# A change to a kernel

A Trainium2 kernel in raw Bass. Each change is traced through the code before it is run; then its result is given, and at the end why.

## The inputs

From the reference program:

~~~python
D_MODEL = 1024
BATCH = 1
SEQ = 256
DEPTH = 1
NSA_WIDTH = D_MODEL // 2
POOL_WIDTH = D_MODEL // 4
SGU_WIDTH = D_MODEL // 4
MIX_WIDTH = NSA_WIDTH + POOL_WIDTH + SGU_WIDTH
NSA_HEADS = 8
NSA_KV_GROUPS = 2
HEADS_PER_GROUP = NSA_HEADS // NSA_KV_GROUPS
HEAD_DIM = NSA_WIDTH // NSA_HEADS
KV_WIDTH = NSA_KV_GROUPS * HEAD_DIM
GATE_WIDTH = NSA_HEADS * 3
CMP_STRIDE = 16
CMP_LEN = 2 * CMP_STRIDE
CMP_HIDDEN = 2 * HEAD_DIM
SEL_BLOCK = 64
SEL_TOPK = 16
N_LOCAL_SEL = 2
SEL_RATIO = SEL_BLOCK // CMP_STRIDE
SEL_AGG = (1.0, 2.0, 2.0, 2.0, 1.0)
FORCE_SCORE = 1e9
WINDOW = 512
Q_BLOCK = 128
REL_BUCKETS = 32
REL_MAX_DIST = 1024
POOL_WINDOWS = (2, 4, 8, 16)
POOL_GROUPS = len(POOL_WINDOWS)
POOL_CH = POOL_WIDTH // POOL_GROUPS
SGU_GROUPS = 4
SGU_CH = SGU_WIDTH // SGU_GROUPS
SGU_CHUNK = 128
IN_WIDTHS = (NSA_WIDTH, KV_WIDTH, KV_WIDTH, KV_WIDTH, KV_WIDTH, KV_WIDTH, KV_WIDTH,
             GATE_WIDTH, POOL_WIDTH, SGU_WIDTH, SGU_WIDTH)
MEM_LEN = 256
def setup_inputs(seed=0):
    out = dict(first_inputs(seed))
    for name, value in second_inputs(seed + 1).items():
        if name != "x":
            out[name + "_2"] = value
    return out
def setup_inputs(seed=0):
    import zlib
    import numpy as np
    out = dict(_drawn_inputs(seed))
    spreads = {}
    factors = {'cmp_b1': 8.0,
     'cmp_b2': 8.0,
     'sgu_norm_b': 8.0,
     'conv_b': 6.794,
     'norm_mix_2': 5.807,
     'gdn_norm_2': 8.0,
     'dsa_q_norm_2': 8.0,
     'dsa_k_norm_2': 8.0,
     'conv_dw_b_2': 8.0,
     'conv_ln_g_2': 64.0,
     'conv_ln_b_2': 43.938,
     'norm_mem_2': 8.0,
     'norm_cross_2': 8.0,
     'xa_q_norm_2': 8.0,
     'xa_k_norm_2': 8.0,
     'norm_mlp_2': 15.185}
    for name, (base, spread) in spreads.items():
        noise = np.random.default_rng([zlib.crc32(name.encode()), seed]).standard_normal(out[name].shape)
        drawn = base * np.exp(spread * noise) if base else spread * noise
        out[name] = __import__('jax').numpy.asarray(drawn.astype(out[name].dtype))
    for name, factor in factors.items():
        out[name] = (out[name] * factor).astype(out[name].dtype)
    return out
~~~

## The kernel

This version passes the check below. Parts that the changes do not touch are left out, as marked.

~~~python
from contextlib import ExitStack
import numpy as np
import concourse.bass as bass
from concourse import mybir
F32 = mybir.dt.float32
F32R = mybir.dt.float32r
ALU = mybir.AluOpType
ACT = mybir.ActivationFunctionType
AX = mybir.AxisListType.X
P = 128
SEQ = 256
TT = SEQ // P
D = 1024
KD = D // P
EPS = 1e-6
MASKED = -1e30
LARGEST = 3.4e38
HEADS = 8
GROUPS = 2
HG = HEADS // GROUPS
HEAD_ORDER = tuple(g * HG + i for i in range(HG) for g in range(GROUPS))
DK = 64
CMP_STRIDE = 16
CMP_LEN = 32
NCMP = SEQ // CMP_STRIDE - 1
# ... lines 26 to 29 left out
POOL_WINDOWS = (2, 4, 8, 16)
REL_BUCKETS = 32
# ... lines 32 to 37 stand in the diff
DSA_HEADS = 4
DSA_TOPK = 64
# ... lines 40 to 44 left out
def t5_bucket(dist):
# ... lines 46 to 48 left out
    scale = np.float32(np.log(REL_MAX_DIST / exact))
# ... lines 50 to 52 left out
    at, out = 0, {}
# ... lines 54 to 57 left out
PAR, NPAR = columns([
# ... lines 59 to 61 left out
    ("conv_w", FFN_PAIRS * 6), ("conv_b", FFN_PAIRS * 2), ("gdn_conv", 48), ("a_log", 1), ("dt_bias", 1),
    ("gdn_norm", 1), ("w_qb", 512), ("w_qi", 512), ("w_kvb", 128), ("dq_norm", 1), ("dk_norm", 1),
    ("conv_dw", 2 * CONV_TAPS), ("dw_b", 2), ("ln_g", 2), ("ln_b", 2), ("xq_norm", 1), ("xk_norm", 1),
# ... lines 65 to 73 stand in the diff
EPS_VALUES = [EPS, 64 * EPS, P * EPS, 0, 0, 0, 0, 0]
GAIN = {n: i for i, n in enumerate(["mix", "memkv", "mem", "ffn", "mix2", "mem2", "cross", "mlp"])}
def shape_constants():
    c = np.zeros((P, NCON), np.float32)
    def put(name, a):
        lo, hi = CON[name]
        c[:a.shape[0], lo:hi] = a.reshape(a.shape[0], hi - lo)
    i = np.arange(P)
    row, col = i[:, None], i[None, :]
    same = row // CHUNK == col // CHUNK
    r64, c64 = row % CHUNK, np.arange(CHUNK)[None, :]
    put("ident", np.eye(P))
    put("neg_half", np.full((P, 8), -0.5))
# ... lines 87 to 103 stand in the diff
    counts = np.zeros((P, 2, SEQ), np.float32)
# ... lines 105 to 112 stand in the diff
    h = np.zeros((REL_BUCKETS + 1, DIST_COLS), np.float32)
    h[np.where(dist < 0, REL_BUCKETS, t5_bucket(dist)), np.arange(DIST_COLS)] = 1
# ... lines 115 to 136 left out
NORMED = [(n, t, half) for n in ("mix", "memkv", "mem", "mem2", "ffn", "mix2", "cross", "mlp") for t in range(TT)
# ... lines 138 to 140 left out
def plan():
    tiles = []
# ... lines 143 to 150 left out
    tiles.extend((n,) for n in ("q0", "q1", "bias_row", "kcvc", "kskw", "vsvw", "gates_parts", "pool", "gates", "u"))
# ... lines 152 to 155 left out
        tiles.extend(("cmp_s", t, g) for g in range(GROUPS))
# ... lines 157 to 172 left out
    tiles.extend((n,) for n in ("ug0", "ug1", "cq", "ck", "ab_parts", "dq", "dqi", "dk", "abw", "ab"))
# ... lines 174 to 183 left out
    tiles.extend((n, t) for n in ("gu", "gw") for t in range(TT))
# ... lines 185 to 193 left out
            tiles.extend(("row_all", "xk", i) for i in range(2))
# ... lines 195 to 214 left out
    for j in range(MLP_UNITS + MLP_LAG):
        if j < MLP_UNITS:
            units.append(("m1", j))
# ... lines 218 to 224 stand in the diff
    return tiles, units, fills
def block_kernel(nc, a, out):
    ctx = ExitStack()
    with ctx:
# ... lines 229 to 234 left out
        with nc.sbuf_tensor("x_normed", [P, TT, D], F32) as xn:
# ... lines 236 to 239 left out
        par = sb("par", [P, NPAR])
# ... lines 241 to 246 left out
        with nc.sbuf_tensor("arena", [P, ARENA], F32) as arena:
# ... lines 248 to 254 left out
        def parc(name):
            return par[:, PAR[name][0]:PAR[name][1]]
        def conc(name):
            return con[:, CON[name][0]:CON[name][1]]
        def cut(at, *shape):
            n = int(np.prod(shape))
            assert at + n <= ARENA
            v = arena[:, at:at + n]
            if len(shape) == 1:
                return v
            names = "abcd"[:len(shape)]
            return v.rearrange(f"p ({' '.join(names)}) -> p {' '.join(names)}", **dict(zip(names, shape)))
# ... lines 267 to 272 left out
        def eps_col(v):
            k = CON["eps"][0] + EPS_VALUES.index(v)
            return con[:, k:k + 1]
        ident = conc("ident")
        gains = parc("gains").rearrange("p (s k) -> p s k", k=KD)
        tiles, units, fills = plan()
# ... lines 279 to 281 left out
        tile_full = sem("tile_full")
        tile_read = [sem(f"tile_read{b}") for b in range(NB)]
        acc_full = sem("acc_full")
        acc_read = sem("acc_read")
        unit_loaded = [sem(f"unit_loaded{s}") for s in range(RING)]
        unit_spent = sem("unit_spent")
        def bank(name):
            return banks[TILE[name] % NB]
        def full(name):
            return tile_full, TILE[name] + 1
        def drained(name):
            return tile_read[TILE[name] % NB], TILE[name] // NB + 1
        def reader(name):
            return tile_read[TILE[name] % NB]
        def acc(name):
            return accs[FILL[name] % 4]
        def acc_filled(name):
            return acc_full, FILL[name] + 1
        def acc_drained(name):
            return acc_read, FILL[name] + 1
# ... lines 302 to 353 left out
        rstd_ready = sem("rstd_ready")
# ... lines 355 to 357 left out
        normed = sem("x_normed_ready")
# ... lines 359 to 401 left out
        softplus_ln = sem("softplus_ln_ready")
        decay_sum = sem("decay_summed")
        decay_exp = sem("decay_exps_ready")
        rows_ready = sem("gate_rows_ready")
# ... lines 406 to 422 left out
        qT = cut(0, 4, SEQ)
        toeplitz = cut(1024, HEADS, SEQ)
        pairs = cut(3072, 2, GROUPS, SEQ)
# ... lines 426 to 505 left out
        dsq = cut(2432, 2, SEQ)
        dsk = cut(2944, SEQ)
        w_idx = cut(3968, TT, 4)
        gate_parts = cut(15872, SEQ)
        ab_parts = cut(11840, SEQ)
# ... lines 511 to 524 left out
        gate_rows = cut(15424, 4, SEQ)
        row_tmp = cut(17472, 2, SEQ)
        gate_cols = cut(18496, TT, 4, GDN_HEADS)
# ... lines 528 to 533 stand in the diff
        xv = post_gain[:, :].rearrange("p (s n) -> p s n", s=TT)
        bke, kdec, bv, u_n, wT = [[cut(1024 * i + 512 * t, GDN_HEADS, P) for t in range(TT)] for i in range(5, 10)]
        pair_of = [cut(512 * t, GDN_HEADS, 2, CHUNK) for t in range(TT)]
        qkT = [cut(3200 + 256 * t, GDN_HEADS, CHUNK) for t in range(TT)]
        invT = [cut(2048 + 512 * t, GDN_HEADS, P) for t in range(TT)]
        gamma = [cut(9728 + 256 * t, GDN_HEADS, CHUNK) for t in range(TT)]
        step_s = [[cut(8192 + 512 * n + 256 * t, GDN_HEADS, CHUNK) for t in range(TT)] for n in range(2)]
        l2_sq = xn[:, :, :].rearrange("p t d -> p (t d)").rearrange("p (h t) -> p h t", h=8)
        oT = cut(2048, GDN_HEADS, SEQ)
        o_sq = cut(0, GDN_HEADS, SEQ)
# ... lines 544 to 551 left out
        low_half = [cut(2048 + 512 * i, 2, SEQ) for i in range(2)]
        relu2_s = [cut_split(16448 + 1024 * i, 2, 2, SEQ) for i in range(3)]
# ... lines 554 to 560 stand in the diff
            squared.remove(((post, 1), 0))
            squared.insert(squared.index(((stage, 0), 0)), ((post, 1), 0))
        SQUARED = {n: i + 1 for i, n in enumerate(squared)}
# ... lines 564 to 567 left out
        def stat(name, j=0):
            c = 2 * STATI[name] + j
            return stats[:, c:c + 1]
# ... lines 571 to 601 left out
        def cols(w, lo, n):
            return w[:, :, lo:lo + n]
        def rows(w, i, n=2):
            return w.rearrange("(k p) c -> p k c", p=P)[:, n * i:n * i + n, :]
        def source(u):
# ... lines 607 to 617 left out
            kind, i = u
# ... lines 619 to 673 left out
            def link(ins):
                chain[0] += 1
                ins.then_inc(pool_chain, 1)
                pool.wait_ge(pool_chain, chain[0])
# ... lines 678 to 760 left out
                pool.tensor_copy(pair_of[t][:, :, 1, :], conc("block_eye").unsqueeze(1).broadcast_to([P, GDN_HEADS, CHUNK])
                                 ).then_inc(first_eye, 1)
# ... lines 763 to 792 left out
        def _(act):
            chain = [0]
            def link(ins):
                chain[0] += 1
                ins.then_inc(act_chain, 1)
                act.wait_ge(act_chain, chain[0])
# ... lines 799 to 806 left out
            def drain(name, dst, src, func=ACT.Copy, **kw):
                act.wait_ge(*full(name))
                return act.activation(dst, src, func, **kw)
# ... lines 810 to 841 left out
            act.dma_start(xn[:, :, :], a["mem"].rearrange("(t p) d -> p t d", p=P)).then_inc(mem_in, 16)
            act.wait_ge(*drained(("kcvc",)))
            for g in range(GROUPS):
                src = kcvcT[DK * g:DK * g + DK]
                act.dma_start(pairs[0:DK, :, g, :], src).then_inc(shifted_in, 16)
                act.dma_start(pairs[DK:P, :, g, 0:SEQ - 1], src[:, :, 1:SEQ]).then_inc(shifted_in, 16)
            high_parts(upto("pool"))
            drain(("kskw",), keysT, halves(("kskw",))).then_inc(reader(("kskw",)), 1)
            high_parts(upto("u"))
            drain(("vsvw",), values.rearrange("p j t d -> p t j d"),
                  bank(("vsvw",))[:, :].rearrange("p (t j d) -> p t j d", t=TT, j=2)).then_inc(reader(("vsvw",)), 1)
            drain(("gates_parts",), gate_parts, bank(("gates_parts",))[:, 0:SEQ]).then_inc(reader(("gates_parts",)), 1)
            high_parts(upto("v"))
            drain(("gates",), gates.rearrange("p t h b -> p t (h b)"),
                  bank(("gates",))[:, 0:48].rearrange("p (t n) -> p t n", t=TT), ACT.Sigmoid).then_inc(reader(("gates",)), 1)
            act.wait_ge(mem_in, 16)
# ... lines 858 to 866 stand in the diff
                  ).then_inc(reader(("cmp_parts",)), 1)
            high_rows("memkv")
# ... lines 869 to 874 left out
            drain(("v",), v_g, halves(("v",)), ACT.Gelu_apprx_tanh).then_inc(reader(("v",)), 1)
            high_parts(upto(("mk", 1)))
            def head_exps(t, first, end):
                for n in range(first, end):
                    h = HEAD_ORDER[n]
                    act.wait_ge(first_max, HEADS * t + n + 1)
                    act.wait_ge(*acc_drained(("s", t, h)))
                    for j in range(2):
                        ins = act.activation(probs[t][h][:, j, :], probs[t][h][:, j, :], ACT.Exp, scale=-1.0,
                                             bias=soft[:, t, 0, h, j + 1:j + 2], accum_out=soft[:, t, 1, h, j + 1:j + 2])
# ... lines 885 to 960 left out
            for hp in range(2):
# ... lines 962 to 964 left out
                for t in range(TT):
                    act.wait_ge(neg_max, TT + 2 * hp + t + 1)
                    for j in range(2):
                        h = 2 * hp + j
                        ins = act.activation(mprobs[t][:, h, :], bank(("ms", t, hp))[:, SEQ * j:SEQ * j + SEQ], ACT.Exp,
                                             bias=msoft[:, t, 0, h:h + 1], accum_out=msoft[:, t, 1, h:h + 1])
# ... lines 971 to 993 left out
            def last_tap(j):
                if j >= 3:
                    act.wait_ge(gated, j - 2)
                for g in range(2):
                    act.wait_ge(*drained(("up_half", j, g)))
                    ins = act.activation(conv[j % 3][:, g, :], up_sum[j % 2][:, g, :], ACT.Identity,
                                         scale=cw[:, j, g, 2:3], bias=cb[:, j, g:g + 1])
# ... lines 1001 to 1034 left out
            drain(("ug1",), gate_s, halves(("ug1",)), ACT.Sigmoid).then_inc(reader(("ug1",)), 1)
            high_parts(upto("ck"))
            drain(("cq",), cqT, halves(("cq",))).then_inc(reader(("cq",)), 1)
            high_parts(upto(("qkv", 0)))
            drain(("ck",), ckvT, bank(("ck",))[:, 0:SEQ])
            act.activation(kidxT, bank(("ck",))[:, SEQ:512], ACT.Copy).then_inc(reader(("ck",)), 1)
            high_parts(upto(("qkv", 1)))
            drain(("ab_parts",), ab_parts, bank(("ab_parts",))[:, 0:SEQ]).then_inc(reader(("ab_parts",)), 1)
            drain(("dq",), dqT, halves(("dq",))).then_inc(reader(("dq",)), 1)
            drain(("dqi",), dqiT, halves(("dqi",))).then_inc(reader(("dqi",)), 1)
            drain(("dk",), dkT, bank(("dk",))[:, 0:SEQ])
            act.activation(dv, bank(("dk",))[:, SEQ:SEQ + P].rearrange("p (t d) -> p t d", t=TT), ACT.Copy
# ... lines 1047 to 1061 stand in the diff
            for i in range(2):
                act.wait_ge(*drained(("xk", i)))
                act.activation(xk_sq[:, 2 * i:2 * i + 2, :], xkT[:, 2 * i:2 * i + 2, :], ACT.Square)
            gconv = parc("gdn_conv").rearrange("p (c w) -> p c w", w=4)
            def gdn_last_tap(i):
                name = ("qkv", i)
                act.wait_ge(*full(name))
                for c in range(2):
                    ins = act.activation(qkv[:, 2 * i + c, :], bank(name)[:, SEQ * c:SEQ * c + SEQ], ACT.Copy,
                                         scale=gconv[:, 2 * i + c, 3:4])
# ... lines 1072 to 1077 left out
            for t in range(TT):
                for par in range(2):
                    f = ("il", 2 * t + par)
                    n = P * (t + 1)
                    act.wait_ge(*acc_filled(f))
# ... lines 1083 to 1094 stand in the diff
                high_parts(upto(("qkv", i)) + 2)
                if i == 5:
# ... lines 1097 to 1099 left out
                if i == 1:
                    for n in range(2):
# ... lines 1102 to 1111 stand in the diff
                    for c in range(0, 8, 2):
                        ins = act.activation(l2_sq[:, c:c + 2, :], qkv[:, c:c + 2, :], ACT.Square)
                    ins.then_inc(row_squares, 1)
            gdn_silu(5)
            drain(("z", 0), zT[:, 0:2, :], halves(("z", 0)), ACT.Silu).then_inc(reader(("z", 0)), 1)
            drain(("z", 1), zT[:, 2:4, :], halves(("z", 1)), ACT.Silu).then_inc(reader(("z", 1)), 1)
            high_parts(upto(("out2", MIX_ORDER[0])))
            act.wait_ge(*acc_drained(("ln_mean", 0)))
            act.activation(conv_sq, conv_y, ACT.Square).then_inc(conv_sq_ready, 1)
            name = ("ln_var",)
            drain(name, conv_sq[:, 0, :], bank(name)[:, 0:SEQ], ACT.Sqrt, scale=1.0 / SEQ, bias=eps_col(EPS)
# ... lines 1123 to 1130 left out
            def sparse_exps(t):
                for par in range(2):
                    act.wait_ge(d_max, 2 * t + par + 1)
                    act.wait_ge(*acc_drained(("dl", 2 * t + par)))
                    for j in range(2):
                        h = 2 * j + par
                        ins = act.activation(dprobs[t][:, h, :], dprobs[t][:, h, :], ACT.Exp, scale=-1.0,
                                             bias=dsoft[:, t, 0, h:h + 1],
# ... lines 1139 to 1164 left out
            for c in range(2):
                ins = act.activation(mixT[:, 6 + c, :], conv_y[:, c, :], ACT.Silu, scale=parc("ln_g")[:, c:c + 1],
                                     bias=parc("ln_b")[:, c:c + 1])
# ... lines 1168 to 1243 left out
        def _(dve):
            chain = [0]
            def link(ins):
                chain[0] += 1
                ins.then_inc(dve_chain, 1)
                dve.wait_ge(dve_chain, chain[0])
# ... lines 1250 to 1259 left out
            def summed(name):
                dve.wait_ge(squares, SQUARED[name, 1])
                dve.scalar_tensor_tensor(out=stat(name), in0=stat(name), scalar=D * EPS, in1=stat(name, 1), op0=ALU.add,
                                         op1=ALU.add).then_inc(sums_ready, 1)
# ... lines 1264 to 1335 left out
            def score_heads(t, first, end):
                n = P * (t + 1)
                for h in HEAD_ORDER[first:end]:
# ... lines 1339 to 1346 left out
                    ins.then_inc(acc_read, 1)
            def compressed_scores(t):
                for g in range(GROUPS):
# ... lines 1350 to 1352 left out
                    dve.tensor_tensor(cmp_p[:, t, hs, 0:NCMP],
                                      bank(name)[:, 0:HG * NCMP].rearrange("p (h c) -> p h c", h=HG),
                                      cmp_bias[:, t, hs, :], ALU.add).then_inc(reader(name), 1)
                dve.wait_ge(*drained(("cmp_s", t, 0)))
                dve.wait_ge(*drained(("cmp_s", t, 1)))
                link(dve.tensor_reduce(soft[:, t, 0, :, 0], cmp_p[:, t, :, 0:NCMP], AX, ALU.max))
                link(dve.tensor_scalar(soft[:, t, 0, :, 0], soft[:, t, 0, :, 0], MASKED / 2, -1.0, ALU.max, ALU.mult))
                dve.tensor_tensor(cmp_p[:, t, :, 0:NCMP], cmp_p[:, t, :, 0:NCMP],
                                  soft[:, t, 0, :, 0:1].broadcast_to([P, HEADS, NCMP]), ALU.add).then_inc(neg_max, 1)
# ... lines 1362 to 1367 stand in the diff
                    low_rows("memkv", t, half)
            low_parts(upto(("mk", 0)))
            score_heads(1, 0, 4)
            for t in range(TT):
                dve.wait_ge(*drained(("v",)))
                link(dve.bn_stats(v_moments[:, t, :], v_g[:, t, :]))
                dve.bn_aggr(stats[:, 2 * STATI[("sgu", t)]:2 * STATI[("sgu", t)] + 2], v_moments[:, t, :]).then_inc(sgu_stat, 1)
# ... lines 1375 to 1575 left out
            def conv_taps(first, end):
                y = conv_y[:, 0, :]
                for w in range(first, min(end, CONV_TAPS)):
                    src = y_pad[:, 0, w:w + SEQ]
# ... lines 1580 to 1596 left out
            def gdn_taps(i):
                name = ("qkv", i)
                dve.wait_ge(tap3, i + 1)
                for s in (1, 2, 3):
                    for c in range(2):
                        o = qkv[:, 2 * i + c, s:SEQ]
                        ins = dve.scalar_tensor_tensor(out=o, in0=bank(name)[:, SEQ * c:SEQ * c + SEQ - s],
                                                       scalar=gconv[:, 2 * i + c, 3 - s:4 - s], in1=o, op0=ALU.mult,
                                                       op1=ALU.add)
# ... lines 1606 to 1629 stand in the diff
            for t in range(TT):
                for par in range(2):
                    dve.wait_ge(*acc_drained(("il", 2 * t + par)))
# ... lines 1633 to 1653 left out
            def row_inverse(tag):
                roots = ROOTS[tag][2]
# ... lines 1656 to 1691 left out
            dve.wait_ge(*acc_filled(f))
# ... lines 1693 to 1695 left out
            ins.then_inc(acc_read, 1)
# ... lines 1697 to 1703 left out
                return bank(name)[:, 0:SEQ].rearrange("p (h i) -> p h i", h=GDN_HEADS)
            for kind in ("kk", "qk"):
# ... lines 1706 to 1712 stand in the diff
            def keys_by_token(t):
                f = ("kA", t)
                dve.wait_ge(*drained(("cols",)))
                dve.wait_ge(*acc_filled(f))
                dve.tensor_tensor(bke[t], acc_heads(f), col(t, 1), ALU.mult)
                dve.tensor_tensor(kdec[t], acc_heads(f), col(t, 2), ALU.mult).then_inc(acc_read, 1)
            def values_by_token(t):
                f = ("vA", t)
                dve.wait_ge(*acc_filled(f))
                dve.tensor_tensor(bv[t], acc_heads(f), col(t, 0), ALU.mult).then_inc(acc_read, 1)
            def conv_scaled():
                dve.wait_ge(*drained(("ln_var",)))
                link(dve.reciprocal(conv_sq[:, 0, :], conv_sq[:, 0, :]))
                dve.tensor_tensor(conv_y, conv_y, conv_sq[:, 0:1, :].broadcast_to([P, 2, SEQ]), ALU.mult).then_inc(conv_norm, 1)
# ... lines 1727 to 1759 left out
            signs = conc("signs").rearrange("p (l i) -> p l i", l=LEVELS)
# ... lines 1761 to 1852 left out
            scale_tile("cross", 0)
            turned_tile("cross", 0)
# ... lines 1855 to 1857 left out
            scale_tile("cross", 1)
            turned_tile("cross", 1)
# ... lines 1860 to 1863 left out
                dve.tensor_scalar(xq_root[:, hp], acc(("xq_sums", hp))[:, 0:4].rearrange("p (t j) -> p t j", t=TT),
                                  P * EPS, None, ALU.add).then_inc(acc_read, 1)
# ... lines 1866 to 1945 left out
        def _(pe):
            def open_tile(name):
                i = TILE[name]
                if i >= NB:
                    pe.wait_ge(tile_read[i % NB], i // NB)
                return banks[i % NB]
# ... lines 1952 to 1974 left out
            def summed(lo, n):
                return conc("sum_parts")[:, lo:lo + n]
# ... lines 1977 to 2157 left out
            def head_rows(h):
                return slice(DK * (h // HG), DK * (h // HG) + DK)
# ... lines 2160 to 2186 left out
            def compress_out():
# ... lines 2188 to 2193 left out
                for j in range(4):
                    for g in range(GROUPS):
                        ins = pe.matmul(ps[32 * j:32 * j + NCMP, 64 + DK * g:64 + DK * g + DK],
                                        cmp_hT[:, 1, NCMP * g:NCMP * g + NCMP], w2[:, 1, :], start=True, stop=True)
# ... lines 2198 to 2209 stand in the diff
                        score_pair(0, i)
            def within_v(step):
# ... lines 2212 to 2427 left out
            ins.then_inc(tile_full, 1)
# ... lines 2429 to 2439 stand in the diff
                pe.wait_ge(acc_read, FILL[f] - 3)
                return acc(f)
            pe.wait_ge(*drained(("dqi",)))
            for t in range(TT):
                for par in range(2):
# ... lines 2445 to 2450 left out
                    ins.then_inc(acc_full, 1)
            split_pair(("qkv", 1), "mix2")
            def pick_row(p, n=P):
# ... lines 2454 to 2488 stand in the diff
            def sum_rows(ps, row, group, squared, start=False, stop=False):
                return pe.matmul(ps[32 * group:32 * group + 32, 0:SEQ], row, squared, start=start, stop=stop)
            def row_col(i):
# ... lines 2492 to 2522 stand in the diff
            ps = open_acc(("ln_mean", 0))
            for c in range(2):
                ins = pe.matmul(ps[:, 0:SEQ], conc("ones"), conv_y[:, c, :], start=(c == 0), stop=(c == 1))
            ins.then_inc(acc_full, 1)
            qT2, kT2, vT2 = qkv[:, 0:4, :], qkv[:, 4:8, :], qkv[:, 8:12, :]
            pe.wait_ge(*acc_drained(("row_l", 3)))
# ... lines 2529 to 2552 left out
            def sparse_probs(t):
                pe.wait_ge(d_weighed, t + 1)
                for par in range(2):
# ... lines 2556 to 2560 left out
                    ins.then_inc(acc_full, 1)
            def sparse_mixed():
                ps = open_tile(("do",))
                pe.wait_ge(*acc_drained(("dpT", 3)))
# ... lines 2565 to 2570 left out
            def four(name, lhs, rhs):
                ps = open_tile(name)
# ... lines 2573 to 2578 stand in the diff
            key_products("qk", qT2)
            by_token("kA", kT2)
# ... lines 2581 to 2643 left out
            for n in range(NCHUNK):
# ... lines 2645 to 2667 left out
                if n:
                    for h in range(GDN_HEADS):
                        pe.matmul(ps[:, CHUNK * h:CHUNK * h + CHUNK], state[(n - 1) % 2][:, h, :],
                                  qeT[:, h, CHUNK * n:CHUNK * n + CHUNK], start=(h == 0), stop=False)
                for h in range(GDN_HEADS):
                    ins = pe.matmul(ps[:, CHUNK * h:CHUNK * h + CHUNK], v_new[r, h, :], qkT[t][r, h, :],
# ... lines 2674 to 2698 stand in the diff
                             lambda n, p, kk, t: act_s["out2"][p][:, 2 * pair[n] + kk, P * t:P * t + P],
                             lambda n: low_there(("mix", "out2", pair[n])), lambda: rows_T("cross", 0))
# ... lines 2701 to 2706 left out
                    ins = token_tile_of_pair(ps, "cross", ("xq", 0), t, c)
# ... lines 2708 to 2821 left out
    both = {}
# ... lines 2823 to 2885 left out
~~~

## The check

Each version is built for the chip and then run in the instruction-level simulator with its race detector on. The run must end, and the outputs must be finite and agree with the reference within bounds. A version can fail by a data race, a semaphore race, a deadlock, NaN or inf, wrong values, a read of memory that it has not written, or a refusal by the build. The simulator fills memory that was never written with NaN and refuses most reads of bytes that still belong to an earlier tile.

## Change 1, to the kernel above

~~~diff
--- before.py
+++ after.py
@@ -32,6 +32,7 @@
 REL_MAX_DIST = 1024
 DIST_COLS = 2 * SEQ
 GDN_HEADS = 4
+GATES = 64
 CHUNK = 64
 NCHUNK = SEQ // CHUNK
 LEVELS = 6
@@ -65,9 +66,9 @@
 ])
 CON, NCON = columns([
     ("ident", 128), ("neg_half", 8), ("eps", 8), ("root_scale", 1), ("root_bias", 1), ("pick_col", 64),
-    ("signs", LEVELS * CHUNK), ("block_eye", CHUNK), ("later", CHUNK), ("neg_pick", 4), ("half_col", 32), ("block_ones", 128),
+    ("signs", LEVELS * CHUNK), ("block_eye", CHUNK), ("later", CHUNK), ("neg_pick", 4), ("half_col", 34), ("block_ones", 128),
     ("ones", 128), ("inv_count", 512), ("chunk_keep", SEQ),
-    ("sum_parts", 32),
+    ("sum_parts", 40),
 ])
 CON_FIRST = CON["root_bias"][1]
 PAR_FIRST = PAR["gains"][1]
@@ -87,17 +88,19 @@
     put("eps", np.tile(np.array(EPS_VALUES, np.float32), (P, 1)))
     c[:, CON["pick_col"][0] + 32] = 1
     kind, group = i % 32, i // 32
-    sparse = (kind == 3) | (kind == 4)
-    put("root_scale", np.where(kind == 0, P, np.where(kind == 2, 1 / P, np.where(sparse & (group == 2), 1 / 64, 1)))[:, None])
-    put("root_bias", np.where(kind == 0, P * EPS, np.where(sparse & (group < 2), 64 * EPS, EPS))[:, None])
-    put("half_col", (np.arange(32)[None, :] == 3 + row // 64).astype(np.float32))
+    queries = (kind < 2) & (group < 2)
+    cross = ((kind == 2) | (kind == 7)) & (group % 2 == 1)
+    sparse = (kind > 2) & (kind < 7)
+    put("root_scale", np.where(queries, P, np.where(cross, 1 / P, np.where(sparse & (group == 2), 1 / 64, 1)))[:, None])
+    put("root_bias", np.where(queries, P * EPS, np.where(sparse & (group == 0), 64 * EPS, EPS))[:, None])
+    put("half_col", (np.arange(34)[None, :] == 5 + row // 64).astype(np.float32))
     put("signs", np.stack([
         (r64 == c64).astype(np.float32)
         - ((r64 // (2 * n) == c64 // (2 * n)) & (r64 % (2 * n) >= n) & (c64 % (2 * n) < n))
         for n in (2 ** level for level in range(LEVELS))], 1))
     put("block_eye", (r64 == c64).astype(np.float32))
     put("later", np.where(c64 >= r64, 0, MASKED))
-    put("neg_pick", -(row == np.arange(4)[None, :]).astype(np.float32))
+    put("neg_pick", -(row % 32 == np.arange(4)[None, :]).astype(np.float32))
     put("block_ones", same.astype(np.float32))
     put("ones", np.ones((P, P)))
     t = np.arange(SEQ)
@@ -105,8 +108,8 @@
     for g, w in enumerate(POOL_WINDOWS):
         counts[64 * (g % 2):64 * (g % 2) + 64, g // 2] = np.float32(1) / np.minimum(t + 1, w).astype(np.float32)
     put("inv_count", counts)
-    put("chunk_keep", np.tile((t % CHUNK != 0).astype(np.float32), (4, 1)))
-    put("sum_parts", np.tile(np.eye(32), (4, 1)))
+    put("chunk_keep", np.tile((t % CHUNK != 0).astype(np.float32), (GATES, 1)))
+    put("sum_parts", np.tile(np.eye(32), (4, 2))[:, 0:40])
     return c
 def bucket_one_hots():
     dist = np.arange(DIST_COLS) - (SEQ - 1)
@@ -218,7 +221,7 @@
         if j >= MLP_LAG:
             units.append(("m2", j - MLP_LAG))
     fills = [("s", t, h) for t in range(TT) for h in HEAD_ORDER]
-    pairs = ("o", "xq_sums", "ga", "row_d", "kA", "vA")
+    pairs = ("o", "xq_sums", "row_d", "kA", "vA")
     for product in ("mv", "o", "out", "wo", "down", "il", "ga", "row_l", "row_d", "ln_mean", "kA", "dl", "vA", "dpT", "out2",
                     "xq_sums", "xwo", "m2"):
         fills += [(product, i) for i in range(1 if product == "ln_mean" else 2 if product in pairs else 4)]
@@ -528,6 +531,8 @@
         state = [cut(at, GDN_HEADS, P) for at in (18528, 512)]
         v_new = cut(19040, GDN_HEADS, P)
         a_rate = cut(19552, 1)
+        gate_par = cut(19554, 2)
+        head_params = par[0:4, PAR["a_log"][0]:PAR["dt_bias"][1]]
         kbT = cut(20480, GDN_HEADS, SEQ)
         qeT = cut(21504, GDN_HEADS, SEQ)
         exp_decay = hT[:, 0:GDN_HEADS, :]
@@ -554,7 +559,7 @@
         xk_sq = mixT[:, 0:4, :]
         root_rows = cut(17984, 2, SEQ)
         ROOTS = {"all": (conc("root_scale"), conc("root_bias"), root_rows[:, 0, :]),
-                 "o": (1.0 / P, eps_col(EPS), root_rows[:, 1, :])}
+                 "o": (1.0 / P, eps_col(EPS)[0:64], root_rows[0:64, 1, :])}
         STATI = {n: i for i, n in enumerate(STATS)}
         squared = [(n, j) for n in STATS if n[0] != "sgu" for j in range(2 if n in SUMMED else 1)]
         for post, stage in BY_TILE[:3]:
@@ -858,9 +863,8 @@
             for t in range(TT):
                 square(("memkv", t), xn[:, t, :])
             drain(("pool",), pool_a[:, :, 16:272], halves(("pool",))).then_inc(reader(("pool",)), 1)
-            for t in range(TT):
-                act.wait_ge(rstd_ready, STATI[("memkv", t)] + 1)
-                act.activation(xn[:, t, :], xn[:, t, :], ACT.Copy, scale=stat(("memkv", t))).then_inc(normed, 1)
+            act.wait_ge(rstd_ready, STATI[("memkv", 0)] + 1)
+            act.activation(xn[:, 0, :], xn[:, 0, :], ACT.Copy, scale=stat(("memkv", 0))).then_inc(normed, 1)
             drain(("u",), uT, halves(("u",)), ACT.Gelu_apprx_tanh).then_inc(reader(("u",)), 1)
             high_parts(upto(("mk", 0)))
             drain(("cmp_parts",), cmp_parts, bank(("cmp_parts",))[:, 0:2 * P].rearrange("p (v d) -> p v d", v=2)
@@ -1047,15 +1051,17 @@
                            ).then_inc(reader(("dk",)), 1)
             name = ("abw",)
             drain(name, w_idx, bank(name)[:, 0:8].rearrange("p (t n) -> p t n", t=TT), ACT.Copy, scale=1.0 / 16
-                  ).then_inc(reader(name), 1)
+                  )
+            act.activation(gate_par[0:GATES, :], bank(name)[0:GATES, 8:10], ACT.Copy).then_inc(reader(name), 1)
             act.wait_ge(rows_cleared, 1)
-            drain(("ab",), row_tmp[0:4, 0, :], bank(("ab",))[0:4, 0:SEQ], ACT.Identity, bias=parc("dt_bias")[0:4, :])
-            act.activation(gate_rows[0:4, 0, :], bank(("ab",))[0:4, SEQ:512], ACT.Sigmoid).then_inc(reader(("ab",)), 1)
+            act.wait_ge(*drained(name))
+            drain(("ab",), row_tmp[0:GATES, 0, :], bank(("ab",))[0:GATES, 0:SEQ], ACT.Identity, bias=gate_par[0:GATES, 1:2])
+            act.activation(gate_rows[0:GATES, 0, :], bank(("ab",))[0:GATES, SEQ:512], ACT.Sigmoid).then_inc(reader(("ab",)), 1)
             act.wait_ge(*drained(("ab",)))
-            link(act.activation(row_tmp[0:4, 1, :], row_tmp[0:4, 0, :], ACT.Abs))
-            link(act.activation(row_tmp[0:4, 1, :], row_tmp[0:4, 1, :], ACT.Exp, scale=-1.0))
-            act.activation(a_rate[0:4, :], parc("a_log")[0:4, :], ACT.Exp)
-            act.activation(row_tmp[0:4, 1, :], row_tmp[0:4, 1, :], ACT.Ln, bias=1.0).then_inc(softplus_ln, 1)
+            link(act.activation(row_tmp[0:GATES, 1, :], row_tmp[0:GATES, 0, :], ACT.Abs))
+            link(act.activation(row_tmp[0:GATES, 1, :], row_tmp[0:GATES, 1, :], ACT.Exp, scale=-1.0))
+            act.activation(a_rate[0:GATES, :], gate_par[0:GATES, 0:1], ACT.Exp)
+            act.activation(row_tmp[0:GATES, 1, :], row_tmp[0:GATES, 1, :], ACT.Ln, bias=1.0).then_inc(softplus_ln, 1)
             act.wait_ge(*drained(("dk",)))
             act.activation(dsq, dqT, ACT.Square)
             act.activation(dsk, dkT, ACT.Square)
@@ -1083,12 +1089,12 @@
                     act.activation(relu_l[t][par], acc(f)[:, 0:2 * n].rearrange("p (j s) -> p j s", j=2), ACT.Relu
                                    ).then_inc(acc_read, 1)
             act.wait_ge(decay_sum, 1)
-            link(act.activation(row_tmp[0:4, 0, :], gate_rows[0:4, 3, :], ACT.Exp))
-            act.activation(gate_rows[0:4, 2, :], gate_rows[0:4, 2, :], ACT.Exp).then_inc(decay_exp, 1)
+            link(act.activation(row_tmp[0:GATES, 0, :], gate_rows[0:GATES, 3, :], ACT.Exp))
+            act.activation(gate_rows[0:GATES, 2, :], gate_rows[0:GATES, 2, :], ACT.Exp).then_inc(decay_exp, 1)
             def row_root(tag):
                 scale, bias, roots = ROOTS[tag]
                 name = ("row_sum", tag)
-                drain(name, roots, bank(name)[:, 0:SEQ], ACT.Sqrt, scale=scale, bias=bias).then_inc(reader(name), 1)
+                drain(name, roots, bank(name)[0:roots.shape[0], 0:SEQ], ACT.Sqrt, scale=scale, bias=bias).then_inc(reader(name), 1)
             for i in range(1, 6):
                 if i == 1:
                     gdn_last_tap(1)
@@ -1102,10 +1108,11 @@
                         drain(("dr", n), exp_decay[:, 2 * n:2 * n + 2, :], halves(("dr", n)), ACT.Exp
                               ).then_inc(reader(("dr", n)), 1)
                     for t in range(TT):
-                        f = ("ga", t)
-                        act.wait_ge(*acc_filled(f))
-                        act.activation(gamma[t], acc(f)[:, 0:SEQ].rearrange("p (h i) -> p h i", h=GDN_HEADS),
-                                       ACT.Exp).then_inc(acc_read, 1)
+                        for g in range(2):
+                            f = ("ga", 2 * t + g)
+                            act.wait_ge(*acc_filled(f))
+                            act.activation(gamma[t][:, 2 * g:2 * g + 2, :], acc(f)[:, 0:P].rearrange("p (h i) -> p h i", h=2),
+                                           ACT.Exp).then_inc(acc_read, 1)
                 gdn_silu(i - 1)
                 if i == 4:
                     act.wait_ge(silu_done, 4)
@@ -1362,6 +1369,9 @@
             score_heads(0, 0, 4)
             low_parts(upto("v"))
             score_heads(0, 4, HEADS)
+            dve.wait_ge(rstd_ready, STATI[("memkv", 1)] + 1)
+            dve.wait_ge(normed, NORMED.index(("memkv", 0, 0)) + 1)
+            dve.tensor_scalar(xn[:, 1, :], xn[:, 1, :], stat(("memkv", 1)), None, ALU.mult).then_inc(normed, 1)
             drain_norm("memkv")
             for t in range(TT):
                 for half in range(2):
@@ -1606,24 +1616,25 @@
                     if s < 3:
                         link(ins)
                 ins.then_inc(reader(name), 1)
-            u_row, ln_row = row_tmp[0:4, 0, :], row_tmp[0:4, 1, :]
-            dec, last_less = gate_rows[0:4, 3, :], gate_rows[0:4, 2, :]
+            u_row, ln_row = row_tmp[0:GATES, 0, :], row_tmp[0:GATES, 1, :]
+            dec, last_less = gate_rows[0:GATES, 3, :], gate_rows[0:GATES, 2, :]
             dve.wait_ge(softplus_ln, 1)
             link(dve.scalar_tensor_tensor(out=ln_row, in0=u_row, scalar=0.0, in1=ln_row, op0=ALU.max, op1=ALU.add))
-            link(dve.tensor_scalar(ln_row, ln_row, a_rate[0:4, :], -1.0, ALU.mult, ALU.mult))
-            link(dve.tensor_tensor_scan(dec, conc("chunk_keep")[0:4, :], ln_row, 0.0, ALU.mult, ALU.add))
+            link(dve.tensor_scalar(ln_row, ln_row, a_rate[0:GATES, :], -1.0, ALU.mult, ALU.mult))
+            link(dve.tensor_tensor_scan(dec, conc("chunk_keep")[0:GATES, :], ln_row, 0.0, ALU.mult, ALU.add))
             def by_chunk(v):
                 return v.rearrange("p (n i) -> p n i", n=NCHUNK)
-            dve.tensor_tensor(by_chunk(last_less), by_chunk(dec)[:, :, CHUNK - 1:CHUNK].broadcast_to([4, NCHUNK, CHUNK]),
+            dve.tensor_tensor(by_chunk(last_less), by_chunk(dec)[:, :, CHUNK - 1:CHUNK].broadcast_to([GATES, NCHUNK, CHUNK]),
                               by_chunk(dec), ALU.subtract).then_inc(decay_sum, 1)
             gdn_taps(0)
             low_parts(upto(("qkv", 2)))
             dve.wait_ge(decay_exp, 1)
-            dve.tensor_tensor(gate_rows[0:4, 1, :], gate_rows[0:4, 0, :], u_row, ALU.mult).then_inc(rows_ready, 1)
+            dve.tensor_tensor(gate_rows[0:GATES, 1, :], gate_rows[0:GATES, 0, :], u_row, ALU.mult).then_inc(rows_ready, 1)
             gdn_taps(1)
             conv_taps(27, CONV_TAPS)
             dve.wait_ge(*full(("cols",)))
-            dve.tensor_copy(gate_cols, bank(("cols",))[:, 0:32].rearrange("p (t k h) -> p t k h", t=TT, k=4)
+            dve.tensor_copy(gate_cols.rearrange("p t k (g c) -> p (t k) g c", g=2),
+                            bank(("cols",))[:, :].rearrange("p (n g c) -> p n g c", n=4 * TT, g=2)[:, :, :, 0:2]
                             ).then_inc(reader(("cols",)), 1)
             low_parts(upto(("qkv", 3)))
             dve.wait_ge(*drained(("abw",)))
@@ -1706,7 +1717,7 @@
                 for t in range(TT):
                     name = (kind, t)
                     dve.wait_ge(*full(name))
-                    dve.wait_ge(*acc_drained(("ga", t)))
+                    dve.wait_ge(*acc_drained(("ga", 2 * t + 1)))
                     dve.tensor_tensor(pair_of[t][:, :, 0, :] if kind == "kk" else qkT[t], blocks_of(name), gamma[t], ALU.mult
                                       ).then_inc(reader(name), 1)
             topk_rounds(1, 2)
@@ -2198,12 +2209,13 @@
                 ins.then_inc(tile_full, 1)
             def compressed_heads(t):
                 pe.wait_ge(*drained(("cmp_kv",)))
-                for g in range(GROUPS):
-                    ps = open_tile(("cmp_s", t, g))
-                    for i in range(HG):
-                        ins = pe.matmul(ps[:, NCMP * i:NCMP * i + NCMP], qT[head_rows(HG * g), i, P * t:P * t + P],
+                tiles_of = [open_tile(("cmp_s", t, g)) for g in range(GROUPS)]
+                for i in range(HG):
+                    for g in range(GROUPS):
+                        ins = pe.matmul(tiles_of[g][:, NCMP * i:NCMP * i + NCMP], qT[head_rows(HG * g), i, P * t:P * t + P],
                                         cmp_kT[head_rows(HG * g), :], start=True, stop=True)
-                    ins.then_inc(tile_full, 1)
+                        if i == HG - 1:
+                            ins.then_inc(tile_full, 1)
             def within_u(step):
                 if step == 11:
                     for i in range(2, 4):
@@ -2429,11 +2441,16 @@
             pe.wait_ge(*drained(("ab_parts",)))
             ps = open_tile(("abw",))
             for t in range(TT):
-                ins = pe.matmul(ps[:, 4 * t:4 * t + 4], ab_parts[:, P * t:P * t + P], summed(8, 4), start=True, stop=True)
+                pe.matmul(ps[:, 4 * t:4 * t + 4], ab_parts[:, P * t:P * t + P], summed(8, 4), start=True, stop=True)
+            for g in range(2):
+                ins = pe.matmul(ps[32 * g:32 * g + 32, 8:10], ident[0:4, 2 * g:2 * g + 32],
+                                head_params, start=True, stop=True)
             ins.then_inc(tile_full, 1)
             ps = open_tile(("ab",))
             for n in range(2):
-                ins = pe.matmul(ps[0:4, SEQ * n:SEQ * n + SEQ], summed(4 * n, 4), ab_parts, start=True, stop=True)
+                for g in range(2):
+                    ins = pe.matmul(ps[32 * g:32 * g + 32, SEQ * n:SEQ * n + SEQ], summed(4 * n + 2 * g, 32), ab_parts,
+                                    start=True, stop=True)
             ins.then_inc(tile_full, 1)
             split_pair(("qkv", 0), "mix2")
             def open_acc(f):
@@ -2454,35 +2471,44 @@
                 return ident[:, p:p + 1].broadcast_to([P, n])
             def in_chunk(half):
                 return slice(CHUNK * half, CHUNK * half + CHUNK)
+            def group_rows(g):
+                return slice(32 * g, 32 * g + 32)
+            def pick_in_group(g, r, n=P):
+                return ident[group_rows(g), 32 * g + r:32 * g + r + 1].broadcast_to([32, n])
             def gate_row(tag, kind):
-                for i in range(2):
-                    ps = open_tile((tag, i))
+                tiles_of = [open_tile((tag, i)) for i in range(2)]
+                for j in range(2):
+                    for i in range(2):
+                        ins = pe.matmul(tiles_of[i][:, SEQ * j:SEQ * j + SEQ], pick_in_group(i, j), gate_rows[group_rows(i), kind, :],
+                                        start=True, stop=True)
+                        if j:
+                            ins.then_inc(tile_full, 1)
+            def decay_differences():
+                for t in range(TT):
+                    tiles_of = [open_acc(("ga", 2 * t + g)) for g in range(2)]
+                    for ps in tiles_of:
+                        pe.matmul(ps[:, 0:P].rearrange("p (h i) -> p h i", h=2), ident,
+                                  conc("later").unsqueeze(1).broadcast_to([P, 2, CHUNK]), start=True, stop=False)
                     for j in range(2):
-                        ins = pe.matmul(ps[:, SEQ * j:SEQ * j + SEQ], pick_row(2 * i + j), gate_rows[:, kind, :],
-                                        start=True, stop=True)
-                    ins.then_inc(tile_full, 1)
-            def decay_differences(t):
-                ps = open_acc(("ga", t))
-                pe.matmul(ps[:, 0:SEQ].rearrange("p (h i) -> p h i", h=GDN_HEADS), ident,
-                          conc("later").unsqueeze(1).broadcast_to([P, GDN_HEADS, CHUNK]), start=True, stop=False)
-                for h in range(GDN_HEADS):
-                    for half in range(2):
-                        dec = gate_rows[:, 3, P * t + CHUNK * half:P * t + CHUNK * half + CHUNK]
-                        o = ps[in_chunk(half), CHUNK * h:CHUNK * h + CHUNK]
-                        pe.matmul(o, pick_row(h, CHUNK), dec, start=False, stop=False)
-                        ins = pe.matmul(o, dec, conc("neg_pick")[:, h:h + 1].broadcast_to([P, CHUNK]), start=False,
-                                        stop=(h == GDN_HEADS - 1))
-                ins.then_inc(acc_full, 1)
+                        for half in range(2):
+                            at = P * t + CHUNK * half
+                            for g in range(2):
+                                dec = gate_rows[group_rows(g), 3, at:at + CHUNK]
+                                o = tiles_of[g][in_chunk(half), CHUNK * j:CHUNK * j + CHUNK]
+                                pe.matmul(o, pick_in_group(g, j, CHUNK), dec, start=False, stop=False)
+                                ins = pe.matmul(o, dec, conc("neg_pick")[group_rows(g), j:j + 1].broadcast_to([32, CHUNK]),
+                                                start=False, stop=(j == 1))
+                                if j == 1 and half == 1:
+                                    ins.then_inc(acc_full, 1)
             pe.wait_ge(decay_sum, 1)
             gate_row("dr", 3)
-            for t in range(TT):
-                decay_differences(t)
+            decay_differences()
             pe.wait_ge(rows_ready, 1)
             ps = open_tile(("cols",))
             for t in range(TT):
                 for kind in range(4):
-                    at = 16 * t + 4 * kind
-                    ins = pe.transpose(ps[:, at:at + 4], gate_rows[0:4, kind, P * t:P * t + P], ident[0:4, 0:4])
+                    at = GATES * (4 * t + kind)
+                    ins = pe.transpose(ps[:, at:at + GATES], gate_rows[0:GATES, kind, P * t:P * t + P], ident[0:GATES, 0:GATES])
             ins.then_inc(tile_full, 1)
             for i in range(2, 6):
                 split_pair(("qkv", i), "mix2")
@@ -2492,31 +2518,35 @@
                 return conc("pick_col")[:, 32 - i:64 - i]
             pe.wait_ge(row_squares, 1)
             ps = open_tile(("row_sum", "all"))
-            for i, squared in enumerate((l2_sq[:, 0:4, :], l2_sq[:, 4:8, :])):
-                for q in range(4):
-                    sum_rows(ps, row_col(i), q, squared[:, q, :], start=(i == 0))
-            for q, squared in enumerate((dsq[:, 0, :], dsq[:, 1, :], dsk)):
-                sum_rows(ps, conc("half_col"), q, squared)
-            for q in range(4):
-                ins = sum_rows(ps, row_col(2), q, xk_sq[:, q, :], stop=True)
-            ins.then_inc(tile_full, 1)
+            half_col = conc("half_col")
+            for j in range(2):
+                for g in range(4):
+                    sum_rows(ps, row_col(j), g, l2_sq[:, 2 * g + j, :], start=(j == 0))
+            sum_rows(ps, half_col[:, 2:34], 0, dsq[:, 0, :])
+            sum_rows(ps, row_col(2), 1, xk_sq[:, 0, :])
+            sum_rows(ps, half_col[:, 2:34], 2, dsk, stop=True)
+            sum_rows(ps, row_col(2), 3, xk_sq[:, 2, :])
+            sum_rows(ps, half_col[:, 0:32], 0, dsq[:, 1, :], stop=True)
+            sum_rows(ps, row_col(7), 1, xk_sq[:, 1, :], stop=True)
+            sum_rows(ps, row_col(7), 3, xk_sq[:, 3, :], stop=True).then_inc(tile_full, 1)
             split_pair(("z", 0), "mix2")
             pe.wait_ge(row_roots["all"], 1)
             roots = ROOTS["all"][2]
-            for i in range(4):
-                ps = open_acc(("row_l", i))
-                for j in range(2):
-                    h = 2 * i + j
-                    ins = pe.matmul(ps[:, SEQ * j:SEQ * j + SEQ], pick_row(32 * (h % 4) + h // 4), roots, start=True, stop=True)
-                ins.then_inc(acc_full, 1)
-            for i, groups in enumerate(((0, 1), (2,))):
-                ps = open_acc(("row_d", i))
-                for n, q in enumerate(groups):
-                    for half in range(2):
-                        ins = pe.matmul(ps[in_chunk(half), SEQ * n:SEQ * n + SEQ], pick_row(32 * q + 3 + half, CHUNK), roots,
-                                        start=True, stop=True)
-                ins.then_inc(acc_full, 1)
+            tiles_of = [open_acc(("row_l", i)) for i in range(4)]
+            for j in range(2):
+                for i in range(4):
+                    ins = pe.matmul(tiles_of[i][:, SEQ * j:SEQ * j + SEQ], pick_in_group(i, j), roots[group_rows(i), :],
+                                    start=True, stop=True)
+                    if j:
+                        ins.then_inc(acc_full, 1)
             gate_row("br", 0)
+            tiles_of = [open_acc(("row_d", i)) for i in range(2)]
+            for i, n, half in ((0, 0, 0), (1, 0, 0), (0, 0, 1), (0, 1, 0), (0, 1, 1), (1, 0, 1)):
+                g = 2 * i
+                ins = pe.matmul(tiles_of[i][in_chunk(half), SEQ * n:SEQ * n + SEQ], pick_in_group(g, 3 + 2 * n + half, CHUNK),
+                                roots[group_rows(g), :], start=True, stop=True)
+                if half and n == 1 - i:
+                    ins.then_inc(acc_full, 1)
             split_pair(("z", 1), "mix2")
             pe.wait_ge(conv_out_low, 1)
             pe.wait_ge(conv_out, 1)
@@ -2573,6 +2603,14 @@
                 for h in range(GDN_HEADS):
                     ins = pe.matmul(ps[:, P * h:P * h + P], lhs(h), rhs(h), start=True, stop=True)
                 ins.then_inc(tile_full, 1)
+            def broadcast_rows(name, groups, rows, src):
+                tiles_of = [open_tile((*name, i)) for i in range(2)]
+                for j in range(2):
+                    for i, g in enumerate(groups):
+                        ins = pe.matmul(tiles_of[i][:, SEQ * j:SEQ * j + SEQ], pick_in_group(g, rows[j]), src[group_rows(g), :],
+                                        start=True, stop=True)
+                        if j:
+                            ins.then_inc(tile_full, 1)
             for i in range(2):
                 pe.wait_ge(*drained(("br", i)))
             key_products("kk", kbT)
@@ -2674,25 +2712,17 @@
                                     start=(n == 0 and h == 0), stop=(h == GDN_HEADS - 1))
                 ins.then_inc(tile_full, 1)
                 if n == 2:
-                    for i in range(2):
-                        ps = open_tile(("row_all", "xk", i))
-                        for j in range(2):
-                            ins = pe.matmul(ps[:, SEQ * j:SEQ * j + SEQ], pick_row(32 * (2 * i + j) + 2), roots,
-                                            start=True, stop=True)
-                        ins.then_inc(tile_full, 1)
+                    broadcast_rows(("row_all", "xk"), (1, 3), (2, 7), roots)
             out2_part(2)
             pe.wait_ge(row_squares, 2)
             ps = open_tile(("row_sum", "o"))
-            for q in range(4):
-                ins = sum_rows(ps, row_col(0), q, o_sq[:, q, :], start=True, stop=True)
+            for j in range(2):
+                for g in range(2):
+                    ins = sum_rows(ps, row_col(j), g, o_sq[:, 2 * g + j, :], start=(j == 0), stop=(j == 1))
             ins.then_inc(tile_full, 1)
             out2_part(4)
             pe.wait_ge(row_roots["o"], 1)
-            for i in range(2):
-                ps = open_tile(("row_all", "o", i))
-                for j in range(2):
-                    ins = pe.matmul(ps[:, SEQ * j:SEQ * j + SEQ], pick_row(32 * (2 * i + j)), ROOTS["o"][2], start=True, stop=True)
-                ins.then_inc(tile_full, 1)
+            broadcast_rows(("row_all", "o"), (0, 1), (0, 1), ROOTS["o"][2])
             out2_part(len(out2_steps))
             pair = MIX_ORDER[2:]
             split_last_units([("out2", c) for c in pair], False,
~~~

### Trace

1. Hunks in order.
- Constants: GATES=64; `half_col` 34 columns; `sum_parts` 40; new `root_scale` and `root_bias` masks; `neg_pick` uses `row % 32`; `chunk_keep` covers 64 rows.
- Fills: "ga" grows from 2 to 4.
- Arena: `gate_par` at 19554, plus `head_params`. ROOTS "o" is cut to 64 rows.
- ACT: memkv tile 0 only; `gate_par` copy; gate ops on 64 partitions; four "ga" drains.
- DVE: memkv tile 1; 64-row gate ops; new "cols" copy; the `acc_drained` index.
- PE: interleaved cmp_s; abw and ab; gate_row; decay_differences; 64-column transposes; row sums; row_l; br before row_d; broadcast_rows.

2. Constants. `summed(4 * n + 2 * g, 32)` reaches 4+2+32=38, within 40. Column c of the tiled eye picks part c%32, so group g, row m takes part 4n+2g+m. Rows 0 and 1 are heads 2g and 2g+1. `half_col` column 5+half is one: the slice 2:34 gives rows 3 and 4, and 0:32 gives rows 5 and 6. `row_col(7)` is columns 25:57, giving row 7. Growth is 10 floats, 40 bytes.

3. Extra gate rows. Could rows 2..31 of a group bring NaN? They are sums over all 128 partitions of `ab_parts`. The old matmul already contracted over all 128 with zero weights, and NaN times 0 would have failed, so the operand is finite. Abs, Exp(-x), Ln(1+y) and the scan stay finite. Softplus is nonnegative, so `dec` and `last_less` are at most 0 and their Exp cannot overflow.

4. `head_params`. `ident[0:4, 2 * g:2 * g + 32]` has K=4, M=32: row m gets parameter 2g+m, or zero past 3. "a_log" and "dt_bias" are adjacent, two columns. Output partitions 0..63, columns 8:10, are what `bank(name)[0:GATES, 8:10]` reads. `start=True` clears bits, not data, as the Trainium skill's PSUM page says, so columns 0:8 survive. Is `par` there? The load waits are left out; dq, earlier on PE, is a projection whose weight columns stand in the same `par`.

5. ACT order. The w_idx drain loses its increment, and the next ACT instruction carries it. ACT is strict FIFO, and the kernel uses this pair form for "ck". Then `act.wait_ge(*drained(name))` stands between the `gate_par` write and its use as bias. `a_rate` follows later still.

6. Arena. v_new ends at 19040+512=19552, a_rate is 19552, gate_par is 19554..19555, kbT begins at 20480. The `gate_par` write precedes the wait on `rows_cleared`. An earlier tenant of 19554 would be in a left-out declaration, so this stays a residual risk.

7. "ga" fills. Let G be the first. `open_acc` waits `acc_read` at least FILL-3: for ga 3 that is G, meaning all il are drained, and ACT does that before its `decay_sum` wait. ACT needs no ga for it, so no cycle. Increments come at j=1, half=1 with g 0 then 1, matching ACT's `2 * t + g`. DVE waits on `("ga", 2 * t + 1)`, which covers both halves of gamma[t].

8. Decay values. The first matmul starts columns 0:128 on all quadrants. For each (j, half, g) the row term adds dec[32g+j] and the column term subtracts it through `neg_pick` row 32g+j, with K=32 on both sides. ACT writes heads 2g and 2g+1 of gamma[t]. g=0 and g=1 use different row tiles but different accumulators, so the row-tile bank hazard is avoided.

9. Later fills. Opening all four row_l needs `acc_read` at R, every ga drained: ACT does it in its i==1 trip without needing row_l. row_d 1 needs D-2, so row_l 0 and 1 are drained. Increments: (0,1,1) for row_d 0, then (1,0,1) for row_d 1, in order.

10. Could br before row_d deadlock? Fills do not share tile banks. The br tiles need earlier tiles of their banks drained, products before row_d in PE's old program. The exact DVE order there is left out, but no printed drain of such a tile waits on row_d.

11. "cols". Eight transposes of 64 columns make 512, one bank. Column 64(4t+kind)+32g+c is what the n,g,c view reads with c in 0:2. The destination merge (t k) has strides 16 and 4, contiguous. Shapes are [P,8,2,2] on both sides.

12. Row sums. l2_sq[2g+j] goes to group g row j: queries in groups 0,1, keys in 2,3, matching `queries`. dsq lands in group 0 rows 3..6 (bias 64 EPS), dsk in group 2 rows 3,4 (scale 1/64, bias EPS). xk lands in groups 1 and 3, rows 2 and 7, matching `cross`. Each group's first write starts all 32 rows, the rest accumulate. Readers: row_l rows 0,1; row_d rows 3+2n+half; xk `(1, 3), (2, 7)`. All agree.

13. "o". Sums fill groups 0,1, rows 0,1, and the drain reads 64 partitions with a 64-row bias. broadcast_rows reads groups (0,1), rows (0,1), head 2i+j. row_inverse takes its operand from ROOTS; its body is left out.

14. Row tiles. gate_row, broadcast_rows and row_l put each row group in its own bank. Starts 0, 32, 64 and 96 are legal positions. In cmp_s, g=0 and g=1 are 64-row tiles in separate banks, and the two tile_full increments come in g order at i=3.

15. memkv. DVE waits for `rstd_ready` of tile 1 and for `normed` of tile 0, then increments, so `normed` keeps its order. ACT's square of xn tile 1 precedes that rstd. ACT's `high_rows("memkv")` now needs DVE's result; its wait is in left-out lines. Is there a cycle? DVE first runs score_heads(0,4,8), whose PE fills come within u at step 11. ACT's earlier `high_parts(upto("u"))` and `high_parts(upto("v"))` cover u and v, so DVE arrives without ACT's high_rows.

16. Weighing. No printed line gives a fault. The riskiest access is PE's read of xn tile 1 after DVE writes it, which rests on the `.then_inc(normed, 1)`. Next is the early `gate_par` write, closed only by arena neighbours as printed. For row-tile bank sharing, `tiles_of[g]` closes the question. The forecast is that the version should pass.

Verdict before the run: it passes the check (chance of passing: 77 in 100).

### Result

The version passed the check.

## Why change 1 passed

A near version failed with a data race:

~~~text
PsumBankConflict: PSUM bank conflict (core 0): PE WRITE(acc2) and the earlier PE WRITE(acc2) both use PSUM bank 6, partitions 0-31, and nothing orders them: the earlier instruction is PE instruction #2831 and engine PE is only synchronized with PE instructions through #2763. PSUM collision: two Tensor Engine matmuls from different row tiles (stationary operands at SBUF partitions 0 and 32, tiling mode 32x64) write the same PSUM bank quadrant (partitions 0-63 and 0-63) without ordering. The PE array runs different row tiles of one tiling mode concurrently; on trn2 this is NRT error 1004 (PSUM_COLLISION) at 4 or more fp32 columns per matmul and silently wrong sums at 1-2 columns.
[cut]
~~~

From that version to this one (the hunks that bear on the fault; 2 others are left out):

~~~diff
--- before.py
+++ after.py
@@ -222,5 +222,5 @@
             units.append(("m2", j - MLP_LAG))
     fills = [("s", t, h) for t in range(TT) for h in HEAD_ORDER]
-    pairs = ("o", "xq_sums", "ga", "row_d", "kA", "vA")
+    pairs = ("o", "xq_sums", "row_d", "kA", "vA")
     for product in ("mv", "o", "out", "wo", "down", "il", "ga", "row_l", "row_d", "ln_mean", "kA", "dl", "vA", "dpT", "out2",
                     "xq_sums", "xwo", "m2"):
@@ -1109,8 +1109,9 @@
                               ).then_inc(reader(("dr", n)), 1)
                     for t in range(TT):
-                        f = ("ga", t)
-                        act.wait_ge(*acc_filled(f))
-                        act.activation(gamma[t], acc(f)[:, 0:SEQ].rearrange("p (h i) -> p h i", h=GDN_HEADS),
-                                       ACT.Exp).then_inc(acc_read, 1)
+                        for g in range(2):
+                            f = ("ga", 2 * t + g)
+                            act.wait_ge(*acc_filled(f))
+                            act.activation(gamma[t][:, 2 * g:2 * g + 2, :], acc(f)[:, 0:P].rearrange("p (h i) -> p h i", h=2),
+                                           ACT.Exp).then_inc(acc_read, 1)
                 gdn_silu(i - 1)
                 if i == 4:
@@ -1716,5 +1718,5 @@
                     name = (kind, t)
                     dve.wait_ge(*full(name))
-                    dve.wait_ge(*acc_drained(("ga", t)))
+                    dve.wait_ge(*acc_drained(("ga", 2 * t + 1)))
                     dve.tensor_tensor(pair_of[t][:, :, 0, :] if kind == "kk" else qkT[t], blocks_of(name), gamma[t], ALU.mult
                                       ).then_inc(reader(name), 1)
@@ -2483,21 +2485,19 @@
                             ins.then_inc(tile_full, 1)
             def decay_differences():
-                tiles_of = [open_acc(("ga", t)) for t in range(TT)]
-                for ps in tiles_of:
-                    pe.matmul(ps[:, 0:SEQ].rearrange("p (h i) -> p h i", h=GDN_HEADS), ident,
-                              conc("later").unsqueeze(1).broadcast_to([P, GDN_HEADS, CHUNK]), start=True, stop=False)
-                for turn in range(2):
+                for t in range(TT):
+                    tiles_of = [open_acc(("ga", 2 * t + g)) for g in range(2)]
+                    for ps in tiles_of:
+                        pe.matmul(ps[:, 0:P].rearrange("p (h i) -> p h i", h=2), ident,
+                                  conc("later").unsqueeze(1).broadcast_to([P, 2, CHUNK]), start=True, stop=False)
                     for j in range(2):
                         for half in range(2):
-                            for t in range(TT):
-                                g = (t + turn) % 2
-                                h = 2 * g + j
-                                at = P * t + CHUNK * half
+                            at = P * t + CHUNK * half
+                            for g in range(2):
                                 dec = gate_rows[group_rows(g), 3, at:at + CHUNK]
-                                o = tiles_of[t][in_chunk(half), CHUNK * h:CHUNK * h + CHUNK]
+                                o = tiles_of[g][in_chunk(half), CHUNK * j:CHUNK * j + CHUNK]
                                 pe.matmul(o, pick_in_group(g, j, CHUNK), dec, start=False, stop=False)
                                 ins = pe.matmul(o, dec, conc("neg_pick")[group_rows(g), j:j + 1].broadcast_to([32, CHUNK]),
-                                                start=False, stop=(turn == 1 and j == 1))
-                                if turn == 1 and j == 1 and half == 1:
+                                                start=False, stop=(j == 1))
+                                if j == 1 and half == 1:
                                     ins.then_inc(acc_full, 1)
             pe.wait_ge(decay_sum, 1)
~~~

The place most easily broken is `decay_differences`. The change turns full 128-row operands (`pick_row`, `gate_rows[:, 3, ...]`) into 32-row ones at partitions 0 and 32, so two row tiles come into play. The passing version opens `("ga", 2 * t + g)` per group and writes `tiles_of[g]`, so each accumulator bank receives 32-row matmuls from one row group only. The opening `ident` matmul uses all 128 rows, hence another tiling mode than the one the message's rule concerns.

The near version opened one accumulator per `t` and wrote `tiles_of[t]` with `g = (t + turn) % 2`. Turn 0 and turn 1 therefore put groups 0 and 1 into the same bank, with no wait between them. Its message fits: stationary operands at partitions 0 and 32, "tiling mode 32x64" (32 rows, 64 columns), one bank, partitions 0-63. The name fits too: 16 + 4 + 2 + 4 + 4 + 4 + 4 = 38 fills stand before `("ga", 0)`, and 38 % 4 = 2, so `accs[FILL[name] % 4]` gives it the third accumulator. No listing ties #2831 to a line.

The rule, that different row tiles may not access one PSUM bank at the same time, stands in the message and in the Trainium skill's PSUM page. In the kernel before the change, full-height operands kept every write of `decay_differences` in one row tile. Four fills then need four ACT drains and the DVE wait on `("ga", 2 * t + 1)`, which are present.

On a chip. No chip run of this version is shown, and a pass in the simulator leaves that open.

The trace in hindsight. The forecast was right. Step 8 decided it: groups 0 and 1 "use different row tiles but different accumulators"; step 14 carries the same check to `gate_row`, `broadcast_rows`, `row_l` and cmp_s. Recounted and holding: 10 added floats, index 38 within 40, ga 3 waiting for G, `row_d` 1 waiting for D-2, 8 × 64 = 512 columns. Step 16 ranked the `xn` read and the early `gate_par` write above the row-tile hazard, though the near run failed on the latter. The pass settles, for the simulator, the doubts in steps 4 (load of `par`), 6 (earlier tenant of 19554), 10 (DVE order), 13 (`row_inverse`) and 15 (`high_rows` wait and the order of fills), all of which rested on left-out lines.

To carry over. When a change cuts matmul operands from full height to 32-row groups, list for each PSUM bank quadrant the start partitions of the stationary operands of all matmuls of one tiling mode that write it, and require one row tile among them or a wait or an explicit drain between different ones.
